# A change to a kernel

A Trainium2 kernel in raw Bass. Each change is traced through the code before it is run; then its result is given, and at the end why.

## The inputs

From the reference program:

~~~python
D_MODEL = 1024
BATCH = 1
SEQ = 512
DEPTH = 2
GRID_W = 64
CTX_LEN = 256
HG_HEADS = 4
HG_DK = 128
HG_DV = 128
HG_WIDTH = HG_HEADS * HG_DK
HG_VWIDTH = HG_HEADS * HG_DV
F_MIN = 1e-30
RET_HEADS = 4
RET_DK = 128
RET_DV = 256
RET_QK = RET_HEADS * RET_DK
RET_V = RET_HEADS * RET_DV
ROPE_BASE = 10000.0
CHUNK = 64
N_GROUPS = 4
EXPERTS_PER_GROUP = 8
N_EXPERTS = N_GROUPS * EXPERTS_PER_GROUP
TOP_K = 2
D_EXPERT = 256
MOE_BLOCK = 128
N_MOD = 6
EPS = 1e-6
IN_SIZES = (HG_WIDTH, HG_WIDTH, HG_WIDTH, HG_VWIDTH, HG_VWIDTH, RET_QK, RET_QK, RET_V, RET_V, D_MODEL, D_MODEL)
D_IN = sum(IN_SIZES)
IN_SPLITS = tuple(int(s) for s in np.cumsum(IN_SIZES)[:-1])
kernel_name = 'hybrid_hgrn2_retention_hmoe_block'
_drawn_inputs = setup_inputs
def setup_inputs(seed: int = 0) -> dict:
    key = jax.random.key(seed)
    ks = jax.random.split(key, 26)
    f32 = jnp.float32
    d = D_MODEL
    def nrm(k, shape, scale):
        return jax.random.normal(k, shape, f32) * scale
    base_decay_logit = jnp.asarray(np.log(2.0 ** (5 + np.arange(RET_HEADS)) - 1.0), f32)
    return {
        'x': nrm(ks[0], (BATCH, SEQ, d), 1.0),
        'c': nrm(ks[1], (BATCH, d), 1.0),
        'ctx': nrm(ks[2], (BATCH, CTX_LEN, d), 1.0),
        'c_ctx': nrm(ks[3], (d,), 1.0),
        'w_mod': nrm(ks[4], (DEPTH, d, N_MOD * d), 0.5 * d ** -0.5),
        'b_mod': nrm(ks[5], (DEPTH, N_MOD * d), 0.02),
        'norm_mix_w': 1.0 + nrm(ks[6], (DEPTH, d), 0.05),
        'norm_ffn_w': 1.0 + nrm(ks[7], (DEPTH, d), 0.05),
        'w_in': nrm(ks[8], (DEPTH, d, D_IN), d ** -0.5),
        'hgrn_lb_logits': nrm(ks[9], (2, DEPTH, HG_WIDTH), 1.0),
        'hgrn_norm_w': 1.0 + nrm(ks[10], (DEPTH, HG_VWIDTH), 0.05),
        'ret_decay_logit': base_decay_logit + nrm(ks[11], (DEPTH, 2, RET_HEADS), 0.1),
        'ret_gn_w': 1.0 + nrm(ks[12], (DEPTH, RET_V), 0.05),
        'w_o_hgrn': nrm(ks[13], (DEPTH, HG_VWIDTH, d), HG_VWIDTH ** -0.5),
        'w_o_ret': nrm(ks[14], (DEPTH, RET_V, d), RET_V ** -0.5),
        'w_out': nrm(ks[15], (DEPTH, d, d), d ** -0.5),
        'router_group_w': nrm(ks[16], (DEPTH, d, N_GROUPS), d ** -0.5),
        'router_group_b': nrm(ks[17], (DEPTH, N_GROUPS), 0.01),
        'router_expert_w': nrm(ks[18], (DEPTH, d, N_EXPERTS), d ** -0.5),
        'router_expert_b': nrm(ks[19], (DEPTH, N_EXPERTS), 0.01),
        'expert_w_gate': nrm(ks[20], (DEPTH, N_EXPERTS, d, D_EXPERT), d ** -0.5),
        'expert_w_up': nrm(ks[21], (DEPTH, N_EXPERTS, d, D_EXPERT), d ** -0.5),
        'expert_w_down': nrm(ks[22], (DEPTH, N_EXPERTS, D_EXPERT, d), D_EXPERT ** -0.5),
        'final_norm_w': 1.0 + nrm(ks[23], (d,), 0.05),
    }
def setup_inputs(seed=0):
    import zlib
    import numpy as np
    out = dict(_drawn_inputs(seed))
    spreads = {}
    factors = {'hgrn_lb_logits': 6.256,
     'hgrn_norm_w': 4.887,
     'ret_gn_w': 4.771,
     'router_group_b': 45.223,
     'router_expert_b': 22.775,
     'norm_ffn_w': 2.721}
    for name, (base, spread) in spreads.items():
        noise = np.random.default_rng([zlib.crc32(name.encode()), seed]).standard_normal(out[name].shape)
        drawn = base * np.exp(spread * noise) if base else spread * noise
        out[name] = jnp.asarray(drawn.astype(out[name].dtype))
    for name, factor in factors.items():
        out[name] = (out[name] * factor).astype(out[name].dtype)
    return out
~~~

## The kernel

This version passes the check below. Parts that the changes do not touch are left out, as marked.

~~~python
from contextlib import ExitStack
import concourse.bass as bass
from concourse import mybir
F32 = mybir.dt.float32
F32R = mybir.dt.float32r
BF16 = mybir.dt.bfloat16
I32 = mybir.dt.int32
U32 = mybir.dt.uint32
ALU = mybir.AluOpType
ACT = mybir.ActivationFunctionType
AX = mybir.AxisListType
P = 128
D = 1024
KD = D // P
LAT, CTX = 512, 256
TOK = CTX + LAT
TT = TOK // P
DEPTH = 2
SEG = ((0, CTX, 1), (CTX, TOK, 0))
HEADS = 4
# ... lines 21 to 24 left out
NPART = TOK // PART
# ... lines 26 to 39 left out
GROUPS = [("ff", 512, 0), ("fb", 1024, 0), ("q", 0, 0), ("v", 1536, 1), ("g", 2048, 0),
# ... lines 41 to 53 left out
NMOD = 6 * D // 512
USES = NMOD + len(GROUPS) + 4
V_BMOD, V_MIX, V_FFN, V_HGN, V_GN, V_FIN, V_RB, V_LB, V_N = 0, 48, 56, 64, 68, 76, 84, 85, 101
PER_LAYER = {}
for _n, _names in (
        (NMOD, "mod_mm mod_ev"), (len(TILES), "proj_mm proj_ev"), (len(TILES) + 16, "whi wlo"), (HEADS * TT, "rghi rglo"), (KD, "mhi mlo"), (KD, "y_mm y_ev out_mm sq_mix sq_ffn"),
        (16 * 12, "vec_ld"), (1, "final_vec idx0 plan slots vec_mm modT_mm ms_mix ms_ffn rstd_mix rstd_ffn lg_mm lgT Lg_mm rank_mm amod"),
        (16 * STEPS // 2, "spill0 spill1"), (16, "rot_ld x_spill x_back wohg mc_ld idx_clr idxs"), (HEADS, "hgate oT_mm hr"), (16, "rg_ld dist_ld"),
        (HEADS * TT, "pv_mm rg_done on ro_ev roT_mm rvar rr"), (48 * HEADS // 2, "rqkv0 rqkv1"), (32 * KD // 2, "gab0 gab1"),
        (2 * KD, "x_mid hlo h_mix h_ffn hm_mix hm_ffn"), (TT, "hstg hrow_mm yc_mm"), (16 * TT // 2, "hrow0 hrow1"),
        (32 * TT, "idx_sc"), (KD * TT, "x_end"), (UNITS, "ql kl dcy f k k1 lnf dd ee"),
        (2 * UNITS, "sc_ev sc_mm kT kT_mm pS_mm scT o_mmh o_evh"), (13 * 2 * HEADS, "S"), (8 * HEADS, "rsc_ev rsc_mm"),
        (2 * HEADS, "rot_mm rot"), (2, "Mb gd"), (3, "gx"), (1, "onehot idx_mm idxs"), (TT, "yc yp"), (3, "pre pre_a"), (4 * HEADS, "dt"), (4 * TT, "m8"),
# ... lines 67 to 69 left out
def first_tile(L):
    return 0 if L < DEPTH - 1 else CTX // P
def tiles(L):
    return range(first_tile(L), TT)
def ntile(L):
    return len(tiles(L))
def segs(L):
    return SEG if L < DEPTH - 1 else SEG[1:]
def silent(L, u):
    return L == DEPTH - 1 and u % NPART == 0
def spoken(L, u):
    return sum(not silent(L, v) for v in range(u))
def unit(u):
    h, r = divmod(u, 2 * NPART)
    d, n = divmod(r, NPART)
    part = n if d == 0 or n == 0 else NPART - n
    return h, d, n, part
def build(nc, a):
    with ExitStack() as ctx:
# ... lines 89 to 91 left out
        def sem(name):
            if name not in sems:
                sems[name] = ctx.enter_context(nc.semaphore(name))
            return sems[name]
        def after(name, L, n):
            return sem(name), L * PER_LAYER.get(name, 0) + n
        at = -(-nc.sbuf_base // 32) * 32
        xT = sb("xT", [P, KD, TOK])
        hT = sb("hT", [P, KD, TOK])
        ring = sb("ring", [P, 2, KD, 512])
        hhi = nc.alloc_sbuf_tensor_at("hhi", [P, KD, TOK], F32R, offset=at)
        hlo = nc.alloc_sbuf_tensor_at("hlo", [P, KD, TOK], F32R, offset=at + 4 * KD * TOK)
# ... lines 104 to 111 left out
        modT = sb("modT", [P, 48, 2])
        amod = sb("amod", [P, 2, KD, 2])
# ... lines 114 to 119 left out
        whi = nc.alloc_sbuf_tensor_at("whi", [P, KD, 512], F32R, offset=at + 4 * 25760)
# ... lines 121 to 124 left out
        def ar(off, n, **kw):
            assert off + n <= AR
            v = arena[:, off:off + n]
# ... lines 128 to 134 stand in the diff
        sig = [ar(3072, 3072, a=4), ar(6144, 3072, a=4)]
        hv = ar(9216, 3072, a=TT)
        hgate = ar(12288, 3072, a=4)
# ... lines 138 to 148 left out
        kTs = ar(22796, P)
# ... lines 150 to 156 left out
        rqk = [ar(0, 1536, a=2), ar(1536, 1536, a=2)]
        rv = [ar(3072, 1536, a=TT), ar(4608, 1536, a=TT)]
        NROT = 2 * LAT + P
        rot = ar(6144, NROT)
        cosT, sinT, perm = rot[:, 0:LAT], rot[:, LAT:2 * LAT], rot[:, 2 * LAT:NROT]
# ... lines 162 to 200 left out
        ps = ctx.enter_context(nc.psum_tensor("ps", [P, 8, 512], F32))
# ... lines 202 to 226 left out
        def ring_ready(eng, L, n):
            i = L * USES + n
            eng.wait_ge(sem(f"ring{i % 2}"), 16 * (i // 2 + 1))
# ... lines 230 to 240 left out
        def head_gate(dve, L, h):
            dve.wait_ge(*after("oT_mm", L, h + 1))
            s0 = first_tile(L) * P
            dve.scalar_tensor_tensor(out=hgate[:, h, s0:TOK], in0=pair(6)[:, s0:TOK], scalar=vec[:, V_HGN + h:V_HGN + h + 1],
                                     in1=hgate[:, h, s0:TOK], op0=ALU.mult, op1=ALU.mult).then_inc(sem("hgate"), 1)
# ... lines 246 to 260 left out
        def _(sp):
            def fill(i):
# ... lines 263 to 266 left out
                sp.dma_start(ring[:, i % 2], stream[i][2]).then_inc(sem(f"ring{i % 2}"), 16)
            def head_load(L, h):
                s0 = first_tile(L) * P
                ld = sem(f"rqkv{h % 2}")
                sp.dma_start(rqk[h % 2][:, 0, s0:TOK], scr[h][:, s0:TOK]).then_inc(ld, 16)
                sp.dma_start(rqk[h % 2][:, 1], scr[4 + h]).then_inc(ld, 16)
# ... lines 273 to 303 left out
            def modulation_weights(L):
                for n in range(NMOD):
                    if n == NMOD - 3:
                        if L:
                            sp.wait_ge(*after("x_end", L - 1, KD * ntile(L - 1)))
                        else:
                            sp.wait_ge(sem("x_cp"), KD)
                        sp.dma_start(xsp, xT[:]).then_inc(sem("x_spill"), 16)
# ... lines 312 to 321 left out
            for L in range(DEPTH):
# ... lines 323 to 325 left out
                for k, (g, m) in enumerate(TILES):
# ... lines 327 to 341 left out
                    if i == EARLY:
# ... lines 343 to 345 left out
                        sp.dma_start(rot, a["rc"][:, 0:NROT]).then_inc(sem("rot_ld"), 16)
# ... lines 347 to 357 left out
                for h in range(2, HEADS):
                    sp.wait_ge(*after("pv_mm", L, ntile(L) * (h - 1)))
                    head_load(L, h)
                sp.wait_ge(*after("rg_done", L, HEADS * ntile(L)))
# ... lines 362 to 369 left out
                sp.dma_start(xT[:], xsp).then_inc(sem("x_back"), 16)
                fill(base + NMOD + len(GROUPS) + 2 + 2)
                fill(base + NMOD + len(GROUPS) + 3 + 2)
                sp.wait_ge(*after("x_mid", L, len(segs(L)) * KD))
# ... lines 374 to 376 left out
                for t in tiles(L):
                    sp.wait_ge(*after("hstg", L, t - first_tile(L) + 1))
# ... lines 379 to 408 left out
        def _(pe):
# ... lines 410 to 439 left out
            for L in range(DEPTH):
# ... lines 441 to 445 left out
                pe.wait_ge(*after("mod_ev", L, NMOD))
# ... lines 447 to 450 left out
                def head_transposes(h):
                    pe.wait_ge(*after("on", L, ntile(L) * (h + 1)))
                    for t in tiles(L):
                        mm = pe.transpose(pair(6)[:, t * P:(t + 1) * P], oacc[:, t, :], ident)
                    mm.then_inc(sem("oT_mm"), 1)
                def unit_products(u):
                    h, d, n, part = unit(u)
                    quiet = silent(L, u)
# ... lines 459 to 467 left out
                    for p_ in range(2):
# ... lines 469 to 472 left out
                        if q:
                            pe.wait_ge(*after("S", L, HEADS_S(u, 2 * p_)))
                        pe.transpose(ps[:, 6, 0:P], KL[:, kslot, p * P:(p + 1) * P], ident).then_inc(sem("kT_mm"), 1)
# ... lines 476 to 487 left out
                        pe.wait_ge(*after("kT", L, q + 1))
                        for j in range(2):
                            mm = pe.matmul(ps[:, 7 - j, P:2 * P], kTs[j * C:(j + 1) * C, :],
                                           hv[j * C:(j + 1) * C, tt, h * P:(h + 1) * P], start=True, stop=True)
                        mm.then_inc(sem("pS_mm"), 1)
                        yield
                        if quiet:
# ... lines 495 to 498 left out
                        for j_ in range(2):
                            j = j_ if d == 0 else 1 - j_
                            c = n * 4 + 2 * p_ + j_
                            pe.matmul(ps[j * C:(j + 1) * C, 5, 0:P], scT[j * C:(j + 1) * C, :],
                                      hv[j * C:(j + 1) * C, tt, h * P:(h + 1) * P], start=True, stop=False)
                            pe.wait_ge(*after("S", L, HEADS_S(u, 2 * p_ + j_)))
# ... lines 505 to 508 left out
                for k, (g, m) in enumerate(TILES):
# ... lines 510 to 514 left out
                    wl, wh = wlo[:, (L * USES + NMOD + g) % 2], whi
                    if tm:
                        cols = slice(256 * (m // 2), 256 * (m // 2) + 256)
                        for t in range(3):
                            rows = slice((3 * (m % 2) + t) * P, (3 * (m % 2) + t + 1) * P)
                            out = tokens(b)[:, t * 256:(t + 1) * 256]
                            for k8 in range(KD):
                                if t * KD + k8 in (3, 7, 11, 15, 19):
                                    next(pieces, None)
                                pe.matmul(out, hhi[:, k8, rows], wh[:, k8, cols], start=k8 == 0, stop=False)
                                pe.matmul(out, hhi[:, k8, rows], wl[:, k8, cols], start=False, stop=False)
                                mm = pe.matmul(out, hlo[:, k8, rows], wh[:, k8, cols], start=False, stop=k8 == KD - 1)
                    else:
                        cols = slice(m * P, (m + 1) * P)
                        T = SEG[bool(tile_start(L, name)):]
                        for k8 in range(KD):
                            if k == 0:
                                pe.wait_ge(*after("hlo", L, 2 * (k8 + 1)))
                            if k8 in (1, 3, 4, 5, 7):
                                next(pieces, None)
                            seg_mm(b, wh[:, k8, cols], hhi[:, k8, :], k8 == 0, False, T)
                            seg_mm(b, wh[:, k8, cols], hlo[:, k8, :], False, False, T)
                            mm = seg_mm(b, wl[:, k8, cols], hhi[:, k8, :], False, k8 == KD - 1, T)
# ... lines 538 to 541 left out
                            pass
                        pieces = unit_products(UNIT_AT[st])
                        next(pieces)
                for _piece in pieces:
# ... lines 546 to 560 stand in the diff
                        if n >= 4 or h:
                            pe.wait_ge(*after("rsc_ev", L, i - 3))
                        pe.matmul(ps[:, n % 4, 0:q1 - q0], qk[:, 1, s0:s0 + P], qk[:, 0, q0:q1],
                                  start=True, stop=True).then_inc(sem("rsc_mm"), 1)
                    for t in tiles(L):
                        i = ntile(L) * h + t - first_tile(L)
                        b = 4 + i % 2
                        terms = [n for n, (s0, q0, q1) in enumerate(SCORES) if q0 <= t * P < q1]
                        if i >= 2:
                            pe.wait_ge(*after("ro_ev", L, i - 1))
                        pe.wait_ge(*after("rsc_ev", L, nscore(L) * h + max(terms) + 1))
                        for n in terms:
                            s0, q0, q1 = SCORES[n]
                            o = PT_AT[n] + t * P - q0
# ... lines 575 to 580 stand in the diff
                            ret_transposes(pe, L, i - 1)
                ret_transposes(pe, L, HEADS * ntile(L) - 1)
                wohg = hT[:].rearrange("p k t -> p (k t)")[:, 0:4096].rearrange("p (k n) -> p k n", k=4)
                pe.wait_ge(*after("wohg", L, 16))
                pe.wait_ge(*after("rg_done", L, HEADS * ntile(L)))
                pe.wait_ge(*after("rglo", L, HEADS * ntile(L)))
                for m in range(KD):
# ... lines 588 to 591 left out
                    for k in range(4):
                        seg_mm(b, wohg[:, k, m * P:(m + 1) * P], hgate[:, k, :], k == 0, k == 3, segs(L))
                    pe.wait_ge(*after("wlo", L, len(TILES) + m + 1))
                    for k in range(KD):
                        seg_mm(b + 2, whi[:, k, cols], hhi[:, k, :], k == 0, False, segs(L))
                        seg_mm(b + 2, whi[:, k, cols], rglo[:, k, :], False, False, segs(L))
                        mm = seg_mm(b + 2, wlo[:, slot, k, cols], hhi[:, k, :], False, k == KD - 1, segs(L))
                    mm.then_inc(sem("y_mm"), 1)
                pe.wait_ge(*after("y_ev", L, KD))
                for m in range(KD):
# ... lines 602 to 604 left out
                    if m >= 2:
                        pe.wait_ge(*after("x_mid", L, len(segs(L)) * (m - 1)))
                    for k in range(KD):
                        if m == 0:
                            pe.wait_ge(*after("mlo", L, k + 1))
                        seg_mm(b, whi[:, k, cols], mhi(k), k == 0, False, segs(L))
                        seg_mm(b, whi[:, k, cols], mlo[:, k, :], False, False, segs(L))
# ... lines 612 to 619 stand in the diff
                for t in tiles(L):
                    i = t - first_tile(L)
                    mm = pe.transpose(ps[:, 1, i * 36:(i + 1) * 36], lgT[0:36, t * P:(t + 1) * P], ident[0:36, 0:36])
                mm.then_inc(sem("Lg_mm"), 1)
                def rows(t):
                    b = 4 + 2 * (t % 2)
                    if t - first_tile(L) >= 2:
                        pe.wait_ge(*after("hstg", L, t - first_tile(L) - 1))
                    for k in range(KD):
                        mm = pe.transpose(pair(b)[:, k * P:(k + 1) * P], hT[:, k, t * P:(t + 1) * P], ident)
# ... lines 630 to 633 left out
                nt = ntile(L)
# ... lines 635 to 648 left out
                pe.wait_ge(*after("hstg", L, ntile(L)))
# ... lines 650 to 710 left out
                if L + 1 < DEPTH:
                    for g in range(2 + ntile(L), NMOD):
                        modulation(L + 1, g)
            norm_sum("_ffn", DEPTH, SEG[1:])
            pe.wait_ge(sem("h_fin"), KD)
            for t in range(LAT // P):
# ... lines 717 to 719 left out
                for m in range(KD):
                    mm = pe.transpose(pair(b)[:, m * P:(m + 1) * P], hT[:, m, CTX + t * P:CTX + (t + 1) * P], ident)
                mm.then_inc(sem("hrow_mm"), 1)
        @block.scalar
        def _(act):
# ... lines 725 to 734 left out
            def norm_squares(tag, L, s0=0, sq=hT):
                for m in range(KD):
                    act.activation(sq[:, m, s0:TOK], xT[:, m, s0:TOK], ACT.Square).then_inc(sem(f"sq{tag}"), 1)
            def norm_rstd(tag, L, s0=0):
                log_exp()
                act.wait_ge(*after(f"ms{tag}", L, 1))
                link(act.activation(rstd[:, s0:TOK], tokens(0)[:, s0:TOK], ACT.Ln, bias=eps[:]))
                act.activation(rstd[:, s0:TOK], rstd[:, s0:TOK], ACT.Exp, scale=-0.5).then_inc(sem(f"rstd{tag}"), 1)
            def norm_shift(tag, L, shift, T=SEG):
                n = 0
                for m in range(KD):
                    for s0, s1, s in T:
                        n += 1
                        act.wait_ge(*after(f"hm{tag}", L, n))
                        act.activation(hT[:, m, s0:s1], hT[:, m, s0:s1], ACT.Identity,
                                       bias=modT[:, shift * 8 + m, s:s + 1]).then_inc(sem(f"h{tag}"), 1)
            def modulation_row(L, g):
                act.wait_ge(*after("mod_mm", L, g + 1))
                act.activation(mrow[0:2, g * 512:(g + 1) * 512], ps[0:2, 4 + g % 2, :], ACT.Copy).then_inc(sem("mod_ev"), 1)
# ... lines 754 to 757 left out
            act.activation(eps[:], eps[:], ACT.Copy).then_inc(sem("cT"), 1)
            for L in range(DEPTH):
                if L == 0:
                    for g in range(NMOD):
# ... lines 762 to 765 left out
                act.activation(lbm[:, 1, :], lbm[:, 1, :], ACT.Exp).then_inc(sem("pre_a"), 1)
                link(act.activation(dec[:, 1, :], dec[:, 1, :], ACT.Exp, scale=-1.0))
                act.activation(dec[:, 1, :], dec[:, 1, :], ACT.Ln, bias=1.0).then_inc(sem("pre_a"), 1)
                act.wait_ge(sem("x_cp"), KD)
# ... lines 770 to 775 stand in the diff
                n = 0
                for m in range(KD):
                    for s0, s1, s in SEG:
                        n += 1
# ... lines 780 to 793 stand in the diff
                    act.activation(gg[:, :, 1:C + 1], ff.rearrange("p (c t) -> p c t", t=C), ACT.Ln).then_inc(sem("lnf"), 1)
                def unit_exp(u):
                    act.wait_ge(*after("dd", L, u + 1))
                    e = E[:, 0:8:7, :] if silent(L, u) else E
                    act.activation(e, e, ACT.Exp).then_inc(sem("ee"), 1)
                def head_norm(h):
# ... lines 800 to 803 left out
                    t0 = first_tile(L)
                    link(act.activation(ss[:, 8 + t0:8 + TT], ss[:, t0:TT], ACT.Ln, scale=1.0 / P, bias=eps[:]))
                    act.activation(ss[:, 8 + t0:8 + TT], ss[:, 8 + t0:8 + TT], ACT.Exp, scale=-0.5).then_inc(sem("hr"), 1)
                for k, (g, m) in enumerate(TILES):
# ... lines 808 to 824 left out
                    elif name == "v":
                        ins = act.activation(hv[:, 3 * (m % 2):3 * (m % 2) + 3, 256 * (m // 2):256 * (m // 2) + 256],
                                             src.rearrange("p (t n) -> p t n", t=3), ACT.Copy)
                    else:
                        if st >= 2:
                            act.wait_ge(*after(f"spill{st % 2}", L, 16 * (st // 2)))
                        fn = {"rg": ACT.Silu, "ga": ACT.Sigmoid, "gb": ACT.Sigmoid}.get(name[:2], ACT.Copy)
# ... lines 832 to 835 left out
                    for q in LAST_USE.get(k, ()):
                        weights_high(q)
# ... lines 838 to 844 left out
                def gated_high(i):
                    h, t = divmod(i, ntile(L))
                    t += first_tile(L)
                    act.wait_ge(*after("rg_done", L, i + 1))
                    act.activation(hhi[:, 2 * h:2 * h + 2, t * P:(t + 1) * P], rgate[:, 2 * h:2 * h + 2, t * P:(t + 1) * P],
                                   ACT.Copy).then_inc(sem("rghi"), 1)
                def quarter_high(q):
                    slot, cols = split_weights(L, q)
                    if q % 4 == 0:
                        ring_ready(act, L, NMOD + len(GROUPS) + q // 4)
                    if q < 4:
                        act.wait_ge(*after("rsc_ev", L, nscore(L) * HEADS))
                    else:
                        act.wait_ge(*(after("y_mm", L, q - 3) if q < 12 else after("out_mm", L, q - 11)))
# ... lines 859 to 865 stand in the diff
                    act.activation(Wd, XP, ACT.Exp, scale=lf).then_inc(sem("dt"), 1)
# ... lines 867 to 873 stand in the diff
                        act.activation(r, r, ACT.Exp, scale=-0.5).then_inc(sem("rr"), 1)
                        if i:
                            gated_high(i - 1)
                        if h == HEADS - 1 and i % ntile(L) < 4:
                            quarter_high(i % ntile(L))
                gated_high(HEADS * ntile(L) - 1)
                for m in range(KD):
                    quarter_high(m + 4)
                    act.wait_ge(*after("y_ev", L, m + 1))
                    s0 = first_tile(L) * P
                    act.activation(mhi(m)[:, s0:TOK], merged[:, m, s0:TOK], ACT.Copy).then_inc(sem("mhi"), 1)
                for m in range(4):
                    quarter_high(m + 12)
                act.wait_ge(*after("x_mid", L, len(segs(L)) * KD))
                s0 = first_tile(L) * P
                norm_squares("_ffn", L, s0)
                norm_rstd("_ffn", L, s0)
                norm_shift("_ffn", L, 3, segs(L))
                act.wait_ge(*after("lg_mm", L, 1))
                act.activation(lgT[0:36, s0:TOK], tokens(2)[0:36, s0:TOK], ACT.Identity, bias=vec[0:36, V_RB:V_RB + 1]).then_inc(sem("lgT"), 1)
                for t in tiles(L):
                    i = t - first_tile(L)
# ... lines 896 to 898 left out
                    act.activation(hstg[t % 2], pair(4 + 2 * (t % 2)), ACT.Copy).then_inc(sem("hstg"), 1)
                log_exp()
                act.wait_ge(*after("gd", L, 2))
                act.activation(ro[:, 0:ntile(L) * 4], ro[:, 0:ntile(L) * 4], ACT.Exp).then_inc(sem("gx"), 1)
                act.activation(ro[:, 32:32 + ntile(L)], ro[:, 32:32 + ntile(L)], ACT.Exp).then_inc(sem("gx"), 1)
# ... lines 904 to 906 left out
                def gathered(i, b):
# ... lines 908 to 911 left out
                    act.activation(XT[b][:, 0:4, :], ps[:, 0, :].rearrange("p (k t) -> p k t", k=4), ACT.Copy).then_inc(sem(f"xt_a{L}"), 1)
                def blocks(j0, nth, i=None):
# ... lines 914 to 919 left out
                    for b in range(2):
# ... lines 921 to 925 left out
                        act.activation(YB[b][:, 0:512], ps[:, 5, :], ACT.Copy).then_inc(sem(f"yev_a{L}"), 1)
# ... lines 927 to 936 left out
                for i in range(ntile(L)):
                    t = i + first_tile(L)
# ... lines 939 to 945 left out
                if L + 1 < DEPTH:
                    for g in range(2 + ntile(L), NMOD):
                        modulation_row(L + 1, g)
            act.wait_ge(*after("x_end", DEPTH - 1, KD * ntile(DEPTH - 1)))
            norm_squares("_ffn", DEPTH, CTX)
            norm_rstd("_ffn", DEPTH, CTX)
            for t in range(LAT // P):
# ... lines 953 to 955 left out
                act.activation(hstg[t % 2], pair(4 + 2 * (t % 2)), ACT.Copy).then_inc(sem("hstg"), 1)
        @block.vector
        def _(dve):
# ... lines 959 to 963 left out
            def norm_scale(tag, L, w, T=SEG):
                dve.wait_ge(*after(f"rstd{tag}", L, 1))
                for m in range(KD):
                    for s0, s1, s in T:
                        dve.scalar_tensor_tensor(out=hT[:, m, s0:s1], in0=xT[:, m, s0:s1], scalar=w(m, s),
                                                 in1=rstd[:, s0:s1], op0=ALU.mult, op1=ALU.mult).then_inc(sem(f"hm{tag}"), 1)
# ... lines 970 to 973 left out
            for m in range(KD):
                dve.wait_ge(sem("cc_mm"), m + 2)
                dve.tensor_copy(xT[:, m, :], tokens(2 * (m % 2))).then_inc(sem("x_cp"), 1)
            for L in range(DEPTH):
# ... lines 978 to 982 left out
                dve.tensor_tensor(l0, lg[:, 0], mx, ALU.subtract).then_inc(sem("pre"), 1)
                dve.tensor_tensor(l1, lg[:, 1], mx, ALU.subtract).then_inc(sem("pre"), 1)
# ... lines 985 to 988 left out
                link(dve.tensor_tensor(lb, l0, l1, ALU.add))
# ... lines 990 to 992 left out
                else:
                    link(dve.tensor_tensor(l0, l0, om, ALU.mult))
                    link(dve.tensor_tensor(l1, l1, om, ALU.mult))
                    link(dve.tensor_tensor(lb, l0, l1, ALU.add))
                    link(dve.tensor_tensor(lb, lb, l0, ALU.subtract))
                    link(dve.tensor_scalar(lb, lb, 0.0, 1.0 - 1e-6, ALU.max, ALU.min))
                link(dve.tensor_scalar(om, lb, -1.0, 1.0, ALU.mult, ALU.add))
                link(dve.tensor_scalar(dec[:, 2, :], dec[:, 0, :], 0.0, None, ALU.min))
                link(dve.tensor_tensor(dec[:, 3, :], dec[:, 2, :], dec[:, 1, :], ALU.subtract))
                link(dve.tensor_scalar(dec[:, 4, 0:4], dec[:, 3, 0:4], float(CTX), None, ALU.mult))
# ... lines 1003 to 1005 left out
                link(dve.tensor_tensor(modT[:], ps[:, 6, 0:96].rearrange("p (j s) -> p j s", s=2),
                                       vec[:, V_BMOD:V_BMOD + 48].unsqueeze(2).to_broadcast([P, 48, 2]), ALU.add))
                for i, (v0, sc) in enumerate(((V_MIX, 1), (V_FFN, 4))):
                    link(dve.tensor_scalar(amod[:, i], modT[:, sc * 8:sc * 8 + 8, :], 1.0, None, ALU.add))
                    ins = dve.tensor_tensor(amod[:, i], amod[:, i], vec[:, v0:v0 + 8].unsqueeze(2).to_broadcast([P, 8, 2]), ALU.mult)
                    if i == 0:
                        link(ins)
# ... lines 1013 to 1026 stand in the diff
                    dve.wait_ge(*after("whi", L, q + 1))
# ... lines 1028 to 1033 stand in the diff
                def forget(u):
                    h, d, n, part = unit(u)
                    x = sig[d][:, h, part * PART:(part + 1) * PART]
                    lb, om = lbm[:, 2, d * 4 + h:d * 4 + h + 1], lbm[:, 3, d * 4 + h:d * 4 + h + 1]
                    k_ = kk[:, u % 2, :]
                    dve.tensor_scalar(k_, x, -1.0, 1.0, ALU.mult, ALU.add).then_inc(sem("k1"), 1)
                    link(dve.tensor_scalar(ff, x, om, lb, ALU.mult, ALU.add))
# ... lines 1041 to 1043 left out
                def differences(u):
                    h, d, n, part = unit(u)
                    off = 1 - d
                    dve.wait_ge(*after("lnf", L, u + 1))
                    link(dve.tensor_tensor_scan(Pc.rearrange("p c t -> p (c t)"), keep.rearrange("p c t -> p (c t)"),
                                                gg.rearrange("p c t -> p (c t)"), 0.0, ALU.mult, ALU.add))
# ... lines 1050 to 1052 left out
                    for l in range(0 if silent(L, u) else LEVELS):
# ... lines 1054 to 1058 left out
                        dve.tensor_tensor(e[:, :, :, w // 2:w], x[:, :, :, w // 2:w], mid, ALU.subtract)
                        dve.tensor_tensor(e[:, :, :, 0:w // 2], mid, x[:, :, :, 0:w // 2], ALU.subtract)
# ... lines 1061 to 1063 left out
                    dve.tensor_tensor(e[1], last, Pc[:, :, off:off + C], ALU.subtract).then_inc(sem("dd"), 1)
                def queries(u):
                    h, d, n, part = unit(u)
# ... lines 1067 to 1069 left out
                        dve.wait_ge(*after("S", L, HEADS_S(u - 1, 4)))
                    dve.tensor_copy(dcy[:], x).then_inc(sem("dcy"), 1)
                    if silent(L, u):
                        return
# ... lines 1074 to 1079 stand in the diff
                    if n == 0 and p_ == 0:
                        if u:
                            dve.wait_ge(*after("S", L, 13 * (2 * h + d)))
                        dve.memset(S[:, 0, :], 0.0).then_inc(sem("S"), 1)
                    p = p_ if d == 0 else 1 - p_
# ... lines 1085 to 1092 stand in the diff
                                          ALU.mult).then_inc(sem("sc_ev"), 1)
                        dve.wait_ge(*after("sc_ev", L, qo + 1))
                        dve.tensor_reduce(scT, msk.rearrange("p l t -> p t l"), AX.X, ALU.add).then_inc(sem("scT"), 1)
                    dve.wait_ge(*after("dcy", L, u + 1))
                    dve.wait_ge(*after("pS_mm", L, q + 1))
                    for j_ in range(2):
                        j = j_ if d == 0 else 1 - j_
                        c = n * 4 + 2 * p_ + j_
                        dve.wait_ge(*after("S", L, HEADS_S(u, 2 * p_ + j_)))
                        dve.scalar_tensor_tensor(out=S[:, (c + 1) % 3, :], in0=S[:, c % 3, :], scalar=dcy[:, 2 * p + j:2 * p + j + 1],
                                                 in1=ps[:, 7 - j, P:2 * P], op0=ALU.mult, op1=ALU.add).then_inc(sem("S"), 1)
                    if quiet:
                        return
                    dve.wait_ge(*after("o_mmh", L, qo + 1))
                    if d == 0:
                        dve.tensor_copy(oacc[:, tt, :], ps[:, 5, 0:P]).then_inc(sem("o_evh"), 1)
                    else:
                        dve.tensor_tensor(oacc[:, tt, :], ps[:, 5, 0:P], oacc[:, tt, :], ALU.add).then_inc(sem("o_evh"), 1)
                def rotate(h):
                    dve.wait_ge(*after(f"rqkv{h % 2}", L, 48 * (h // 2 + 1)))
                    dve.wait_ge(*after("rot_ld", L, 16))
                    for i in range(2):
                        x = rqk[h % 2][:, i, CTX:TOK]
                        dve.wait_ge(*after("rot_mm", L, 2 * h + i + 1))
                        if i or h or L:
                            dve.wait_ge(*after("rot", L, 2 * h + i))
                        link(dve.tensor_tensor(rtmp, ps[:, i, :], sinT, ALU.mult))
                        link(dve.tensor_tensor(x, x, cosT, ALU.mult))
                        dve.tensor_tensor(x, x, rtmp, ALU.add).then_inc(sem("rot"), 1)
# ... lines 1122 to 1127 left out
                for k, (g, m) in enumerate(TILES):
# ... lines 1129 to 1135 left out
                    u = UNIT_AT[st]
                    queries(u)
                    if u and u % 6 == 0:
# ... lines 1139 to 1145 stand in the diff
                    for q in LAST_USE.get(k, ()):
                        weights_low(q)
                    if u % 6 == 5:
                        dve.wait_ge(*after("hr", L, u // 6 + 1))
                        for t in tiles(L):
                            dve.tensor_scalar(oacc[:, t, :], oacc[:, t, :], ss[:, 8 + t:9 + t], None, ALU.mult).then_inc(sem("on"), 1)
                def quarter_low(q):
                    slot, cols = split_weights(L, q)
# ... lines 1154 to 1168 stand in the diff
                        dve.wait_ge(*after("rsc_mm", L, i + 1))
                        cross = s0 < CTX <= q0
                        tab = Dc if cross else Wd
                        y = (q0 - CTX if cross else q0) - s0 + 384
                        if h:
                            dve.wait_ge(*after("pv_mm", L, ntile(L) * h))
                        dve.tensor_tensor(PT[:, PT_AT[n]:PT_AT[n] + q1 - q0], ps[:, n % 4, 0:q1 - q0], tab[:, y:y + q1 - q0],
                                          ALU.mult).then_inc(sem("rsc_ev"), 1)
                    def ret_norm(i):
# ... lines 1178 to 1186 left out
                        dve.tensor_scalar(on[:, i % 2, :], ps[:, b, 0:DV], mv[:, 0:1], rst[:, 32 + 4 * (i % 2):33 + 4 * (i % 2)],
                                          ALU.subtract, ALU.mult).then_inc(sem("ro_ev"), 1)
                    for n in range(nscore(L)):
                        scores(n)
                    for i in range(ntile(L) * h, ntile(L) * (h + 1)):
                        ret_norm(i)
                        if i == 1:
# ... lines 1194 to 1199 stand in the diff
                quarter_low(3)
                t0 = first_tile(L) * P
                for m in range(KD):
# ... lines 1203 to 1210 left out
                    dve.tensor_tensor(y, y, ytmp[:, t0:TOK], ALU.add).then_inc(sem("y_ev"), 1)
                    quarter_low(m + 4)
                dve.wait_ge(*after("x_back", L, 16))
                for m in range(KD):
                    dve.wait_ge(*after("out_mm", L, m + 1))
                    for s0, s1, s in segs(L):
                        dve.scalar_tensor_tensor(out=xT[:, m, s0:s1], in0=tokens(2 * (m % 2))[:, s0:s1], scalar=modT[:, 16 + m, s:s + 1],
                                                 in1=xT[:, m, s0:s1], op0=ALU.mult, op1=ALU.add).then_inc(sem("x_mid"), 1)
                    if m < 4:
                        quarter_low(m + 12)
                norm_scale("_ffn", L, lambda m, s: amod[:, 1, m, s:s + 1], segs(L))
                dve.wait_ge(*after("mc_ld", L, 16))
                dve.wait_ge(*after("Lg_mm", L, 1))
                nt = ntile(L)
# ... lines 1225 to 1248 left out
                dve.tensor_tensor(gx, Lg[:, 0:nt, 0:NG], mx8[:, :, 0:1].to_broadcast([P, nt, NG]), ALU.subtract).then_inc(sem("gd"), 1)
# ... lines 1250 to 1253 left out
                for g in range(NG):
# ... lines 1255 to 1257 left out
                    if g:
                        link(dve.tensor_tensor(ein, ein, r_(440, nt * NPG, a=nt), ALU.add))
# ... lines 1260 to 1264 left out
                dve.tensor_tensor(d21, mx8e[:, :, 1], mx8e[:, :, 0], ALU.subtract).then_inc(sem("gd"), 1)
# ... lines 1266 to 1272 left out
                dve.tensor_tensor(Mb[:, 0:nt], O1, O2, ALU.add).then_inc(sem("Mb"), 1)
# ... lines 1274 to 1324 left out
                dve.scalar_tensor_tensor(out=idxs[:], in0=ps[:, 3, NBMAX:2 * NBMAX], scalar=float(P), in1=r_(1500, NBMAX),
                                         op0=ALU.mult, op1=ALU.add).then_inc(sem("idxs"), 1)
# ... lines 1327 to 1368 left out
                for t in tiles(L):
# ... lines 1370 to 1374 left out
                    dve.scalar_tensor_tensor(out=XB[t % 2], in0=y[:, D:2 * D], scalar=w12[:, 1, i:i + 1], in1=XB[t % 2],
                                             op0=ALU.mult, op1=ALU.add).then_inc(sem("yc"), 1)
                    dve.wait_ge(*after("yc_mm", L, i + 1))
                    for m in range(KD):
                        x = xT[:, m, t * P:(t + 1) * P]
                        dve.scalar_tensor_tensor(out=x, in0=pair(2 * (t % 2))[:, m * P:(m + 1) * P], scalar=modT[:, 40 + m, s:s + 1],
                                                 in1=x, op0=ALU.mult, op1=ALU.add).then_inc(sem("x_end"), 1)
                dve.wait_ge(*after("x_end", L, KD * ntile(L)))
            dve.wait_ge(*after("rstd_ffn", DEPTH, 1))
            for m in range(KD):
                for s0, s1, s in SEG[1:]:
                    dve.scalar_tensor_tensor(out=hT[:, m, s0:s1], in0=xT[:, m, s0:s1], scalar=vec[:, V_FIN + m:V_FIN + m + 1],
                                             in1=rstd[:, s0:s1], op0=ALU.mult, op1=ALU.mult).then_inc(sem("h_fin"), 1)
        @block.gpsimd
        def _(pool):
# ... lines 1390 to 1397 left out
            for L in range(DEPTH):
                for u in range(UNITS):
                    h, d, n, part = unit(u)
                    pool.wait_ge(*after("ee", L, u + 1))
                    pool.wait_ge(*after("k", L, u + 1))
                    if u:
                        pool.wait_ge(*(after("pS_mm", L, 2 * u) if silent(L, u - 1) else after("o_mmh", L, 2 * spoken(L, u))))
# ... lines 1405 to 1407 left out
                for i in range(HEADS * ntile(L)):
# ... lines 1409 to 1412 left out
                    pool.tensor_tensor(rglo[:, at[0], at[1]], rgate[:, at[0], at[1]], hhi[:, at[0], at[1]].bitcast(F32),
                                       ALU.subtract).then_inc(sem("rglo"), 1)
                s0 = first_tile(L) * P
                for m in range(KD):
                    pool.wait_ge(*after("mhi", L, m + 1))
                    pool.tensor_tensor(mlo[:, m, s0:TOK], merged[:, m, s0:TOK], mhi(m)[:, s0:TOK].bitcast(F32),
                                       ALU.subtract).then_inc(sem("mlo"), 1)
                pool.wait_ge(*after("idxs", L, 1))
                for i in range(2):
                    pool.wait_ge(*after(f"hrow{i}", L, 16 * (ntile(L) // 2)))
# ... lines 1423 to 1447 left out
def HEADS_S(u, n):
    scan, part = divmod(u, NPART)
# ... lines 1450 to 1459 left out
def tables():
    import numpy as np
    f = np.float32
    cst = np.zeros((P, 2 * P + 2 * 7 * C), f)
    cst[:, 0:P] = np.eye(P)
    cst[:, P:2 * P] = 1.0 / D
    s, t = np.meshgrid(np.arange(C), np.arange(C), indexing="ij")
    for d in range(2):
        m = np.zeros((C, 7, C), f)
        for l in range(LEVELS):
            w = C >> l
            same = s // w == t // w
            first, second = (s, t) if d == 0 else (t, s)
            m[:, l, :] = same & (first % w < w // 2) & (second % w >= w // 2)
        m[:, 6, :] = np.eye(C) * QSCALE
        cst[:, 2 * P + d * 7 * C:2 * P + (d + 1) * 7 * C] = np.tile(m.reshape(C, -1), (2, 1))
    rc = np.zeros((P, 2 * LAT + P + 3 * XW), f)
    pos = np.arange(LAT)
    inv = (10000.0 ** (-np.arange(0, 64, 2, dtype=f) / f(64))).astype(f)
    for half, x in enumerate((pos // 64, pos % 64)):
        ang = (inv[:, None] * x[None, :].astype(f)).astype(f)
        for i, sign in ((0, -1.0), (1, 1.0)):
            r = slice(64 * half + 32 * i, 64 * half + 32 * (i + 1))
            rc[r, 0:512] = np.cos(ang)
            rc[r, 512:1024] = sign * np.sin(ang)
    for i in range(P):
        rc[i ^ 32, 1024 + i] = 1.0
    xx = np.arange(XW)[None, :] - 384 - np.arange(P)[:, None]
    rc[:, 1152:1152 + XW] = xx
    rc[:, 1152 + XW:1152 + 2 * XW] = np.maximum(xx, 0)
    rc[:, 1152 + 2 * XW:] = np.maximum(-xx, 0)
    mc = np.zeros((P, MC), f)
    mc[:, 0:P] = np.triu(np.ones((P, P)), 1)
    mc[:, P:P + NBMAX * NE] = np.repeat(np.arange(NBMAX), NE)[None, :]
    mc[:, P + NBMAX * NE:P + NBMAX * NE + NE] = np.arange(NE)[None, :]
    mc[:, P + NBMAX * NE + NE:MC - P - TT - 1] = np.arange(NBMAX)[None, :]
    mc[:, MC - P - TT - 1:MC - TT - 1] = np.arange(P)[None, :]
    mc[:, MC - TT - 1:MC - 1] = np.arange(TT)[None, :]
    mc[:, MC - 1] = np.arange(P)
    return {"cst": cst, "rc": rc, "mc": mc}
# ... lines 1500 to 1515 left out
~~~

## The check

Each version is built for the chip and then run in the instruction-level simulator with its race detector on. The run must end, and the outputs must be finite and agree with the reference within bounds. A version can fail by a data race, a semaphore race, a deadlock, NaN or inf, wrong values, a read of memory that it has not written, or a refusal by the build. The simulator fills memory that was never written with NaN and refuses most reads of bytes that still belong to an earlier tile.

## Change 1, to the kernel above

~~~diff
--- before.py
+++ after.py
@@ -128,7 +128,7 @@
             return v.rearrange("p (a b) -> p a b", **kw) if kw else v
         xrow = ar(0, TT * D, a=TT)
         ccrow = ar(28000, P)[0:16]
-        rstd = ar(28200, TOK)
+        rstd = ar(12288, TOK)
         mrow = hT[:].rearrange("p k t -> p (k t)")
         squares = ar(0, 6144, a=KD)
         hq = ar(0, 3072, a=4)
@@ -546,15 +546,16 @@
                     pass
                 pe.wait_ge(*after("rot_ld", L, 16))
                 pe.wait_ge(*after("proj_ev", L, len(TILES)))
-                for h in range(HEADS):
+                def swapped(h):
                     pe.wait_ge(*after(f"rqkv{h % 2}", L, 48 * (h // 2 + 1)))
-                    qk = rqk[h % 2]
                     if h:
                         pe.wait_ge(*after("rsc_ev", L, nscore(L) * h))
                     for i in range(2):
-                        pe.matmul(ps[:, i, :], perm, qk[:, i, CTX:TOK], start=True, stop=True).then_inc(sem("rot_mm"), 1)
-                    if h == 0:
-                        head_transposes(HEADS - 1)
+                        pe.matmul(ps[:, i, :], perm, rqk[h % 2][:, i, CTX:TOK], start=True, stop=True).then_inc(sem("rot_mm"), 1)
+                swapped(0)
+                head_transposes(HEADS - 1)
+                for h in range(HEADS):
+                    qk = rqk[h % 2]
                     pe.wait_ge(*after("rot", L, 2 * (h + 1)))
                     for n, (s0, q0, q1) in enumerate(SCORES[:nscore(L)]):
                         i = nscore(L) * h + n
@@ -575,6 +576,8 @@
                             mm = pe.matmul(ps[:, b, 0:DV], PT[:, o:o + P], rv[h % 2][:, s0 // P, :], start=n == terms[0],
                                            stop=n == terms[-1])
                         mm.then_inc(sem("pv_mm"), 1)
+                        if h + 1 < HEADS and t == first_tile(L) + 2:
+                            swapped(h + 1)
                         if i == 1:
                             pe.wait_ge(*after("hgate", L, HEADS))
                         if i:
@@ -612,8 +615,8 @@
                         mm = seg_mm(b, wlo[:, slot, k, cols], mhi(k), False, k == KD - 1, segs(L))
                     mm.then_inc(sem("out_mm"), 1)
                 norm_sum("_ffn", L, segs(L))
-                pe.wait_ge(*after("h_ffn", L, len(segs(L)) * KD))
                 for k in range(KD):
+                    pe.wait_ge(*after("h_ffn", L, len(segs(L)) * (k + 1)))
                     mm = seg_mm(2, wrt[:, k, :], hT[:, k, :], k == 0, k == KD - 1, segs(L))
                 mm.then_inc(sem("lg_mm"), 1)
                 pe.wait_ge(*after("lgT", L, 1))
@@ -770,6 +773,14 @@
                 if L:
                     act.wait_ge(*after("x_end", L - 1, KD * ntile(L - 1)))
                 norm_squares("_mix", L, sq=squares)
+                def weights_high(q):
+                    g, m = divmod(q, 4)
+                    if m == 0:
+                        ring_ready(act, L, NMOD + g)
+                    w = ring[:, (L * USES + NMOD + g) % 2, :, m * P:(m + 1) * P]
+                    act.activation(whi[:, :, m * P:(m + 1) * P], w, ACT.Copy).then_inc(sem("whi"), 1)
+                for q in range(4):
+                    weights_high(q)
                 norm_rstd("_mix", L)
                 act.wait_ge(*after("amod", L, 1))
                 act.wait_ge(*after("x_spill", L, 16))
@@ -780,14 +791,6 @@
                         act.wait_ge(*after("hm_mix", L, n))
                         act.activation(hhi[:, m, s0:s1], hT[:, m, s0:s1], ACT.Identity,
                                        bias=modT[:, m, s:s + 1]).then_inc(sem("h_mix"), 1)
-                def weights_high(q):
-                    g, m = divmod(q, 4)
-                    if m == 0:
-                        ring_ready(act, L, NMOD + g)
-                    w = ring[:, (L * USES + NMOD + g) % 2, :, m * P:(m + 1) * P]
-                    act.activation(whi[:, :, m * P:(m + 1) * P], w, ACT.Copy).then_inc(sem("whi"), 1)
-                for q in range(4):
-                    weights_high(q)
                 def unit_log(u):
                     log_exp()
                     act.wait_ge(*after("f", L, u + 1))
@@ -859,7 +862,7 @@
                     act.activation(whi[:, :, cols], ring[:, slot, :, cols], ACT.Copy).then_inc(sem("whi"), 1)
                 log_exp()
                 act.wait_ge(*after("dist_ld", L, 16))
-                for h in range(HEADS):
+                def tables_exp(h):
                     lf, lb = dec[:, 3, h:h + 1], dec[:, 3, 4 + h:5 + h]
                     if h:
                         act.wait_ge(*after("rsc_ev", L, nscore(L) * h))
@@ -867,7 +870,11 @@
                     act.activation(wtmp, XN, ACT.Exp, scale=lb).then_inc(sem("dt"), 1)
                     act.activation(Dc, XX, ACT.Exp, scale=lf, bias=dec[:, 4, h:h + 1]).then_inc(sem("dt"), 1)
                     act.activation(dtmp, XX, ACT.Exp, scale=dec[:, 5, 4 + h:5 + h], bias=dec[:, 4, 4 + h:5 + h]).then_inc(sem("dt"), 1)
+                tables_exp(0)
+                for h in range(HEADS):
                     for i in range(ntile(L) * h, ntile(L) * (h + 1)):
+                        if h + 1 < HEADS and i == ntile(L) * h + 2:
+                            tables_exp(h + 1)
                         act.wait_ge(*after("rvar", L, i + 1))
                         r = rst[:, 32 + 4 * (i % 2):33 + 4 * (i % 2)]
                         link(act.activation(r, rst[:, 17 + 4 * (i % 2):18 + 4 * (i % 2)], ACT.Ln, bias=eps[:]))
@@ -1013,14 +1020,6 @@
                     else:
                         ins.then_inc(sem("amod"), 1)
                 dve.wait_ge(*after("amod", L, 1))
-                norm_scale("_mix", L, lambda m, s: amod[:, 0, m, s:s + 1])
-                n = 0
-                for m in range(KD):
-                    for s0, s1, s in SEG:
-                        n += 1
-                        dve.wait_ge(*after("h_mix", L, n))
-                        dve.scalar_tensor_tensor(out=hlo[:, m, s0:s1], in0=hT[:, m, s0:s1], scalar=modT[:, m, s:s + 1],
-                                                 in1=hhi[:, m, s0:s1].bitcast(F32), op0=ALU.add, op1=ALU.subtract).then_inc(sem("hlo"), 1)
                 def weights_low(q):
                     g, m = divmod(q, 4)
                     slot, cols = (L * USES + NMOD + g) % 2, slice(m * P, (m + 1) * P)
@@ -1028,6 +1027,17 @@
                     dve.tensor_tensor(wlo[:, slot, :, cols], ring[:, slot, :, cols], whi[:, :, cols].bitcast(F32), ALU.subtract).then_inc(sem("wlo"), 1)
                 for q in range(4):
                     weights_low(q)
+                dve.wait_ge(*after("rstd_mix", L, 1))
+                for m in range(KD + 1):
+                    if m < KD:
+                        for s0, s1, s in SEG:
+                            dve.scalar_tensor_tensor(out=hT[:, m, s0:s1], in0=xT[:, m, s0:s1], scalar=amod[:, 0, m, s:s + 1],
+                                                     in1=rstd[:, s0:s1], op0=ALU.mult, op1=ALU.mult).then_inc(sem("hm_mix"), 1)
+                    if m:
+                        for n, (s0, s1, s) in enumerate(SEG):
+                            dve.wait_ge(*after("h_mix", L, 2 * m - 1 + n))
+                            dve.scalar_tensor_tensor(out=hlo[:, m - 1, s0:s1], in0=hT[:, m - 1, s0:s1], scalar=modT[:, m - 1, s:s + 1],
+                                                     in1=hhi[:, m - 1, s0:s1].bitcast(F32), op0=ALU.add, op1=ALU.subtract).then_inc(sem("hlo"), 1)
                 link(dve.memset(keep, 1.0))
                 link(dve.memset(gg, 0.0))
                 link(dve.memset(keep[:, :, 0:1], 0.0))
@@ -1074,6 +1084,11 @@
                     q = hq[:, h, part * PART:(part + 1) * PART].unsqueeze(1).to_broadcast([P, 7, PART])
                     dve.scalar_tensor_tensor(out=QL, in0=E[:, d:d + 7, :], scalar=QSCALE, in1=q, op0=ALU.mult,
                                              op1=ALU.mult).then_inc(sem("ql"), 1)
+                def keys(u, p_):
+                    dve.wait_ge(*after("kT_mm", L, 2 * u + p_ + 1))
+                    if 2 * u + p_:
+                        dve.wait_ge(*after("pS_mm", L, 2 * u + p_))
+                    dve.tensor_copy(kTs, ps[:, 6, 0:P]).then_inc(sem("kT"), 1)
                 def outputs(u, p_):
                     h, d, n, part = unit(u)
                     quiet = silent(L, u)
@@ -1085,8 +1100,6 @@
                     tt = part * 2 + p
                     q = 2 * u + p_
                     qo = 2 * spoken(L, u) + p_
-                    dve.wait_ge(*after("kT_mm", L, q + 1))
-                    dve.tensor_copy(kTs, ps[:, 6, 0:P]).then_inc(sem("kT"), 1)
                     if not quiet:
                         dve.wait_ge(*after("sc_mm", L, qo + 1))
                         dve.tensor_tensor(msk, ps[:, 4, 0:7 * C].rearrange("p (l t) -> p l t", l=7), masks[d],
@@ -1139,7 +1152,9 @@
                         head_gate(dve, L, u // 6 - 1)
                     if u + 1 < UNITS:
                         forget(u + 1)
+                    keys(u, 0)
                     outputs(u, 0)
+                    keys(u, 1)
                     if u + 1 < UNITS:
                         differences(u + 1)
                     outputs(u, 1)
@@ -1154,15 +1169,16 @@
                     dve.wait_ge(*after("whi", L, len(TILES) + q + 1))
                     dve.tensor_tensor(wlo[:, slot, :, cols], ring[:, slot, :, cols], whi[:, :, cols].bitcast(F32),
                                       ALU.subtract).then_inc(sem("wlo"), 1)
-                for h in range(HEADS):
-                    rotate(h)
-                    if h == 0:
-                        head_gate(dve, L, HEADS - 1)
-                    dve.wait_ge(*after("rot", L, 2 * h + 2))
+                def tables(h):
                     dve.wait_ge(*after("dt", L, 4 * (h + 1)))
                     link(dve.tensor_tensor(Wd, Wd, wtmp, ALU.mult))
                     link(dve.tensor_tensor(Wd[:, 384:512], Wd[:, 384:512], ident, ALU.add))
                     link(dve.tensor_tensor(Dc, Dc, dtmp, ALU.add))
+                rotate(0)
+                head_gate(dve, L, HEADS - 1)
+                dve.wait_ge(*after("rot", L, 2))
+                tables(0)
+                for h in range(HEADS):
                     def scores(n):
                         s0, q0, q1 = SCORES[n]
                         i = nscore(L) * h + n
@@ -1194,6 +1210,10 @@
                             dve.wait_ge(*after("rg_ld", L, 16))
                         if i:
                             ret_gate(dve, L, i - 1)
+                        if h + 1 < HEADS and i == ntile(L) * h + 2:
+                            rotate(h + 1)
+                        if h + 1 < HEADS and i == ntile(L) * h + 3:
+                            tables(h + 1)
                         if h == HEADS - 1 and 1 <= i % ntile(L) < 4:
                             quarter_low(i % ntile(L) - 1)
                 ret_gate(dve, L, HEADS * ntile(L) - 1)
~~~

### Trace

Step 1. The diff in order, without judgement.
- `rstd` moves from arena offset 28200 to 12288, size TOK = 768.
- PE retention: the two `perm` products per head become `swapped(h)`, in banks 0 and 1 with semaphore `rot_mm`. For h+1 they are issued in head h after PV tile `first_tile(L) + 2`.
- PE router: the one `h_ffn` wait becomes one per k.
- ACT: `weights_high(0..3)` moves before `norm_rstd("_mix")` (buffer `whi`, semaphore `whi`).
- ACT: `tables_exp(h+1)` runs at tile index 2 of head h (`Wd`, `wtmp`, `Dc`, `dtmp`, semaphore `dt`).
- DVE: `weights_low(0..3)` precedes the norm, and the scale and `hlo` loops interleave (`hm_mix`, `h_mix`, `hlo`).
- DVE: the `kTs` copy leaves `outputs` and becomes `keys(u, p_)`, which also waits on `pS_mm`.
- DVE: `rotate(h+1)` runs at tile index 2 and `tables(h+1)` at index 3.

Step 2. Does `rstd` at 12288..13055 meet live data? It shares bytes with `hgate[:, 0]` (`ar(12288, 3072, a=4)`). In the mix norm, DVE's last `rstd` read precedes the last `hlo`. PE passes k8 = 7 of tile 0 only at `hlo` 16, and the gate tile comes later in TILES. In the ffn norm, ACT first waits for all of `x_mid`. That follows `out_mm`, and PE issues the out products after the last `hgate` read. What MoE data might share those bytes is in lines left out.

Step 3. Is the interleaved norm indexed correctly? `hm_mix` counts 1, 2 for m = 0, and ACT waits on n in the same order. At m = 1 the `hlo` branch waits `h_mix` for 2*1 - 1 + 0 = 1 and then 2, which are the two segments of m-1 = 0. At m = 4 it waits 7 and 8. At m = 8 it waits 15 and 16, the last two. `hhi` is placed at `at`, computed just before `xT`, so ACT's write may cover `xT[m]`; it follows `hm_mix` for that segment and the printed `x_spill` wait. This closes.

Step 4. Can the early `weights_high` stall the norm? ACT issues the squares first, so PE can form `ms_mix` independently. `ring_ready(act, L, NMOD)` needs the fill of use NMOD. The modulation rows on which the freeing of its ring slot depends, through PE's products, come earlier on ACT: for L = 0 at the loop head, for L = 1 at the tail of layer 0. DVE's `weights_low` waits `whi` q+1, and ACT supplies those before `rstd_mix`. No cycle appears.

Step 5. Now the key copy. The new DVE order in a unit is `queries(u)`, `forget(u + 1)`, `keys(u, 0)`, `outputs(u, 0)`, `keys(u, 1)`, `differences(u + 1)`, `outputs(u, 1)`. Previously `outputs` opened with the memset block `if n == 0 and p_ == 0: ... dve.memset(S[:, 0, :], 0.0).then_inc(sem("S"), 1)` and reached `wait_ge(kT_mm, q + 1)` only afterwards. Now `keys(u, 0)` waits on `kT_mm` before that memset is issued.

Does PE need the memset before the transpose that raises `kT_mm`? PE prints `if q: pe.wait_ge(*after("S", L, HEADS_S(u, 2 * p_)))` and then `pe.transpose(ps[:, 6, 0:P], ...).then_inc(sem("kT_mm"), 1)`. The value of `HEADS_S(u, 0)` decides.

Step 6. The return line of `HEADS_S` is left out, but its uses fix it. `scan, part = divmod(u, NPART)` is printed. PER_LAYER gives S 13 * 2 * HEADS, and the memset waits 13 * (2h + d), so each scan has 13 increments: one memset and 3 units of 4 updates, with NPART = 3. The update reading `S[:, c % 3, :]` waits `HEADS_S(u, 2 * p_ + j_)`. At c = 0 its producer is the memset, so the value must include it. `queries` waits `HEADS_S(u - 1, 4)` for all four updates of a unit. Thus the value is 13*scan + 4*part + n + 1; at the end of a scan, 13*scan + 8 + 4 + 1 = 13*(scan + 1), which agrees.

Step 7. First trips.
- u = 0, p_ = 0: q = 0, so the `if q` guard skips PE's S wait. `kT_mm` becomes 1, `keys(0, 0)` passes, the memset makes S = 1, and updates make it 3.
- u = 0, p_ = 1: PE waits S >= 3, met after `outputs(0, 0)`. `keys(0, 1)` waits `kT_mm` 2 and `pS_mm` 1, both reachable. S ends at 5.
- u = 1: PE waits `HEADS_S(1, 0)` = 5, met.
- u = 2: PE waits 9, then 11; S ends at 13.
- u = 3 (h = 0, d = 1, n = 0): PE waits `HEADS_S(3, 0)` = 13 + 1 = 14 before transpose q = 6. S stands at 13, and the 14th increment is the memset in `outputs(3, 0)`. DVE is in `keys(3, 0)`, waiting `kT_mm` >= 7, which has reached only 6.

Step 8. Could another instruction raise S to 14? The printed S increments are the memset and the updates, both inside `outputs`. For u = 3, `queries` and `forget(4)` raise only other semaphores in their printed lines. Each engine's stream stops at its wait, so PE and DVE hold each other. This does not depend on timing.

Step 9. Retention, briefly. `swapped(h + 1)` waits `rsc_ev` nscore*(h+1), so the scores in banks 0 and 1 are read out. The next scores wait `rot` 2*(h+2), which protects the rotation products. `tables_exp(h + 1)` has the same `rsc_ev` guard, and DVE's `dt` waits match 4 per head. With ntile = 4 in layer 1, indices 2 and 3 still exist. `head_load(2)` needs only `pv_mm` of head 0, so `swapped(2)` in head 1 can be fed. Whether `rtmp` shares bytes with `PT` is in lines left out.

Step 10. The router wait for k is len(segs)*(k+1), matching ACT's order per m. Its first value already follows `x_mid`, so bank 2 has been read out. This closes.

Step 11. Weighing. The finding of step 7 is certain on every schedule and comes in the projection phase of layer 0, before the retention changes. The forecast is a deadlock at unit 3: DVE waits for `kT_mm` 7 while PE waits for S 14. It rests on an inference, the value of `HEADS_S`, which the other waits force.

Verdict before the run: it deadlocks (chance of passing: 4 in 100).

### Result

The version deadlocked.

~~~text
DeadlockException: Deadlock detected!
simulate(): machine quiescent with 43 timeline(s) still parked — deadlock:
  core 0 I-12594: parked on SemWait { wait: SyncWait { sync_type: semaphore, id: 226, ant_name: Some("dd"), wait_mode: sem_ge_imm, wait_value: Some(5), wait_reg: None }, receive_overhead_ns: 8 }
  core 0 I-129: parked on SemWait { wait: SyncWait { sync_type: semaphore, id: 110, ant_name: Some("proj_ev"), wait_mode: sem_ge_imm, wait_value: Some(26), wait_reg: None }, receive_overhead_ns: 0 }
  core 0 I-14531: parked on SemWait { wait: SyncWait { sync_type: semaphore, id: 166, ant_name: Some("kT_mm"), wait_mode: sem_ge_imm, wait_value: Some(7), wait_reg: None }, receive_overhead_ns: 11 }
  core 0 I-19098: parked on SemWait { wait: SyncWait { sync_type: semaphore, id: 227, ant_name: Some("ee"), wait_mode: sem_ge_imm, wait_value: Some(5), wait_reg: None }, receive_overhead_ns: 8 }
  core 0 I-2677: parked on SemWait { wait: SyncWait { sync_type: semaphore, id: 171, ant_name: Some("S"), wait_mode: sem_ge_imm, wait_value: Some(14), wait_reg: None }, receive_overhead_ns: 29 }
[cut]
~~~

## Trying a fix

Step 7 found this fault. The message shows DVE's `keys(3, 0)` parked on `kT_mm` 7 and PE parked on `S` 14; the `dd` 5 and `ee` 5 waits follow behind. The scan's `memset` must precede that `kT_mm` wait, so it belongs at the head of `keys`.

~~~diff
--- before.py
+++ after.py
@@ -1086,4 +1086,9 @@
                                              op1=ALU.mult).then_inc(sem("ql"), 1)
                 def keys(u, p_):
+                    h, d, n, part = unit(u)
+                    if n == 0 and p_ == 0:
+                        if u:
+                            dve.wait_ge(*after("S", L, 13 * (2 * h + d)))
+                        dve.memset(S[:, 0, :], 0.0).then_inc(sem("S"), 1)
                     dve.wait_ge(*after("kT_mm", L, 2 * u + p_ + 1))
                     if 2 * u + p_:
@@ -1093,8 +1098,4 @@
                     h, d, n, part = unit(u)
                     quiet = silent(L, u)
-                    if n == 0 and p_ == 0:
-                        if u:
-                            dve.wait_ge(*after("S", L, 13 * (2 * h + d)))
-                        dve.memset(S[:, 0, :], 0.0).then_inc(sem("S"), 1)
                     p = p_ if d == 0 else 1 - p_
                     tt = part * 2 + p
~~~

At unit 3 the memset waits for `S` 13, which unit 2 has supplied, and raises it to 14. PE can then transpose and raise `kT_mm` to 7. The memset count stays one per scan, and it still follows `outputs(u - 1, 1)`, so no earlier state is lost. The remaining risk lies in later parts the deadlock hid: the new place of `rstd` against left-out buffers, and `rtmp` against `PT` when `rotate(h + 1)` runs early. Chance of passing: 70 in 100.

The patched version passed the check.

The run confirms that with the memset ahead of the `kT_mm` wait, all later units and both layers finish. It does not test the new place of `rstd` or the early `rotate(h + 1)` alone, and the patched version was not run on a chip. The patch cures the fault and gives up nothing of the change: `keys` still runs ahead of `outputs`. The memset could equally stand in the unit loop, just before `keys(u, 0)`.

## Why change 1 failed

The deciding rule comes from the code: one engine's stream stops at an unmet wait, and here each awaited increment stands behind the other wait. In the kernel before the change, `outputs` issued the memset first and waited for `kT_mm` afterwards. A chip would hang too (not run); the Trainium skill's page on debugging hangs lists unsatisfiable semaphore waits as a cause.

The trace in hindsight. The forecast was right, and steps 5 to 8 decided it. Step 6 rested on the left-out return line of `HEADS_S` and inferred 13*scan + 4*part + n + 1; the parked wait on S 14 confirms that value at u = 3. Step 4's ring fill, step 2's MoE data over `rstd` and step 9's `rtmp` against `PT` also rested on left-out lines. The failing run stopped before the retention and MoE code; the patched version keeps those changes and passed the check, which settles nothing about the chip.

To carry over. When a semaphore wait is moved earlier on an in-order engine, list the increments it now precedes, and check whether the producer of the awaited value waits on one of them, directly or through another engine, at the first trip and at every restart of the inner sequence, where a guard such as `if q:` no longer hides it.
